# Fold the transposition and splitting of x1 into the start of the retrieval stage, with a reordered prologue for the first head

A Trainium2 kernel in raw Bass, reviewed for correctness before it was run.

## The reference

~~~python
import math
import jax, jax.numpy as jnp
from jax import lax
import numpy as np
D_MODEL = 1024
BATCH = 1
SEQ = 1024
DEPTH = 1
CHUNK = 64
GDN_HEADS = 4
GDN_HEAD_DIM = 128
GDN_WIDTH = GDN_HEADS * GDN_HEAD_DIM
GDN_CONV = 4
SWA_HEADS = 8
SWA_KV_HEADS = 2
SWA_HEAD_DIM = 64
SWA_WIDTH = SWA_HEADS * SWA_HEAD_DIM
SWA_KV_WIDTH = SWA_KV_HEADS * SWA_HEAD_DIM
SWA_WINDOW = 128
SWA_WIN_CHUNKS = SWA_WINDOW // CHUNK
MIX_WIDTH = GDN_WIDTH + SWA_WIDTH
IN_SIZES = (3 * GDN_WIDTH, GDN_WIDTH, GDN_HEADS, GDN_HEADS, SWA_WIDTH, SWA_KV_WIDTH, SWA_KV_WIDTH)
IN_WIDTH = 4 * GDN_WIDTH + 2 * GDN_HEADS + SWA_WIDTH + 2 * SWA_KV_WIDTH
PEER_HEADS = 8
PEER_N_KEYS = 128
PEER_N_EXPERTS = PEER_N_KEYS * PEER_N_KEYS
PEER_QUERY_DIM = 256
PEER_HALF = PEER_QUERY_DIM // 2
PEER_TOPK = 16
PEER_TOKEN_BLOCK = 128
DEEPNORM_ALPHA = (2.0 * DEPTH) ** 0.25
DEEPNORM_BETA = (8.0 * DEPTH) ** -0.25
LN_EPS = 1e-5
RMS_EPS = 1e-6
L2_EPS = 1e-6
kernel_name = 'hybrid_gdn_swa_sink_peer_deepnorm'
def layer_norm(x, g, b):
    xf = x.astype(jnp.float32)
    mu = jnp.mean(xf, -1, keepdims=True)
    var = jnp.mean(jnp.square(xf - mu), -1, keepdims=True)
    y = (xf - mu) * lax.rsqrt(var + LN_EPS) * g.astype(jnp.float32) + b.astype(jnp.float32)
    return y.astype(x.dtype)
def l2_normalize(t):
    t = t.astype(jnp.float32)
    return t * lax.rsqrt(jnp.sum(t * t, -1, keepdims=True) + L2_EPS)
def causal_depthwise_conv(x, w):
    k = w.shape[0]
    return lax.conv_general_dilated(
        x, w[:, None, :].astype(x.dtype), window_strides=(1,), padding=[(k - 1, 0)],
        dimension_numbers=('NWC', 'WIO', 'NWC'), feature_group_count=x.shape[-1])
def gated_delta_rule_chunked(q, k, v, g, beta):
    B, H, S, Dk = q.shape
    Dv = v.shape[-1]
    nc = S // CHUNK
    q = q.reshape(B, H, nc, CHUNK, Dk)
    k = k.reshape(B, H, nc, CHUNK, Dk)
    v = v.reshape(B, H, nc, CHUNK, Dv)
    beta = beta.reshape(B, H, nc, CHUNK)
    gam = jnp.cumsum(g.reshape(B, H, nc, CHUNK), axis=-1)
    pos = jnp.arange(CHUNK)
    incl = pos[:, None] >= pos[None, :]
    decay = jnp.exp(jnp.where(incl, gam[..., :, None] - gam[..., None, :], -jnp.inf))
    strict_decay = jnp.where(pos[:, None] > pos[None, :], decay, 0.0)
    a_mat = beta[..., :, None] * strict_decay * jnp.einsum('bhnid,bhnjd->bhnij', k, k)
    rhs = jnp.concatenate([beta[..., None] * v, (beta * jnp.exp(gam))[..., None] * k], axis=-1)
    sol = lax.linalg.triangular_solve(a_mat, rhs, left_side=True, lower=True, unit_diagonal=True)
    u_v, w = sol[..., :Dv], sol[..., Dv:]
    qk = jnp.einsum('bhnid,bhnjd->bhnij', q, k) * decay
    q_dec = q * jnp.exp(gam)[..., None]
    k_dec = k * jnp.exp(gam[..., -1:] - gam)[..., None]
    chunk_decay = jnp.exp(gam[..., -1])
    def step(state, xs):
        u_v_c, w_c, qk_c, q_c, k_c, d_c = xs
        u = u_v_c - jnp.einsum('bhik,bhkv->bhiv', w_c, state)
        o = jnp.einsum('bhik,bhkv->bhiv', q_c, state) + jnp.einsum('bhij,bhjv->bhiv', qk_c, u)
        state = d_c[..., None, None] * state + jnp.einsum('bhik,bhiv->bhkv', k_c, u)
        return state, o
    xs = tuple(jnp.moveaxis(t, 2, 0) for t in (u_v, w, qk, q_dec, k_dec, chunk_decay))
    state0 = jnp.zeros((B, H, Dk, Dv), jnp.float32)
    _, o = lax.scan(step, state0, xs)
    return jnp.moveaxis(o, 0, 2).reshape(B, H, S, Dv)
def gated_deltanet(qkv, z, b_raw, a_raw, conv_w, a_log, dt_bias, norm_w):
    B, S, _ = qkv.shape
    f32 = jnp.float32
    qkv = jax.nn.silu(causal_depthwise_conv(qkv, conv_w))
    q, k, v = jnp.split(qkv, 3, axis=-1)
    heads = lambda t: t.reshape(B, S, GDN_HEADS, GDN_HEAD_DIM).transpose(0, 2, 1, 3)
    q = l2_normalize(heads(q)) * GDN_HEAD_DIM ** -0.5
    k = l2_normalize(heads(k))
    v = heads(v).astype(f32)
    beta = jax.nn.sigmoid(b_raw.astype(f32)).transpose(0, 2, 1)
    g = (-jnp.exp(a_log.astype(f32)) * jax.nn.softplus(a_raw.astype(f32) + dt_bias.astype(f32))).transpose(0, 2, 1)
    o = gated_delta_rule_chunked(q, k, v, g, beta).transpose(0, 2, 1, 3)
    o = o * lax.rsqrt(jnp.mean(o * o, -1, keepdims=True) + RMS_EPS) * norm_w.astype(f32)
    o = o * jax.nn.silu(z.astype(f32)).reshape(B, S, GDN_HEADS, GDN_HEAD_DIM)
    return o.reshape(B, S, GDN_WIDTH).astype(qkv.dtype)
def sliding_window_sink_attention(q, k, v, sinks):
    B, S, _, D = q.shape
    nc = S // CHUNK
    grp = SWA_HEADS // SWA_KV_HEADS
    qc = q.astype(jnp.float32).reshape(B, nc, CHUNK, SWA_KV_HEADS, grp, D)
    def band(t):
        t = t.astype(jnp.float32).reshape(B, nc, CHUNK, SWA_KV_HEADS, D)
        t = jnp.concatenate([jnp.zeros((B, SWA_WIN_CHUNKS - 1, CHUNK, SWA_KV_HEADS, D), t.dtype), t], axis=1)
        return jnp.concatenate([t[:, i:i + nc] for i in range(SWA_WIN_CHUNKS)], axis=2)
    kb, vb = band(k), band(v)
    key_chunk = jnp.arange(nc)[:, None] - (SWA_WIN_CHUNKS - 1) + jnp.arange(SWA_WIN_CHUNKS)[None, :]
    valid = jnp.repeat(key_chunk >= 0, CHUNK, axis=1)
    s = jnp.einsum('bnqhgd,bnkhd->bnhgqk', qc, kb) * D ** -0.5
    s = jnp.where(valid[None, :, None, None, None, :], s, -jnp.inf)
    sink = sinks.astype(jnp.float32).reshape(1, 1, SWA_KV_HEADS, grp, 1, 1)
    m = jnp.maximum(jnp.max(s, -1, keepdims=True), sink)
    p = jnp.exp(s - m)
    p = p / (jnp.sum(p, -1, keepdims=True) + jnp.exp(sink - m))
    o = jnp.einsum('bnhgqk,bnkhd->bnqhgd', p, vb)
    return o.reshape(B, S, SWA_HEADS * D).astype(q.dtype)
def token_mixer(x, w_in, conv_w, a_log, dt_bias, norm_w, sinks, w_out):
    B, S, _ = x.shape
    proj = x @ w_in
    split_at = np.cumsum(IN_SIZES)[:-1].tolist()
    qkv, z, b_raw, a_raw, sq, sk, sv = jnp.split(proj, split_at, axis=-1)
    gdn = gated_deltanet(qkv, z, b_raw, a_raw, conv_w, a_log, dt_bias, norm_w)
    swa = sliding_window_sink_attention(
        sq.reshape(B, S, SWA_HEADS, SWA_HEAD_DIM),
        sk.reshape(B, S, SWA_KV_HEADS, SWA_HEAD_DIM),
        sv.reshape(B, S, SWA_KV_HEADS, SWA_HEAD_DIM), sinks)
    return jnp.concatenate([gdn, swa], axis=-1) @ w_out
def peer_ffn(x, wq, k1, k2, u, v):
    B, S, D = x.shape
    f32 = jnp.float32
    xt = x.reshape(-1, D)
    n_tok = xt.shape[0]
    q = (xt @ wq).astype(f32).reshape(n_tok, PEER_HEADS, 2, PEER_HALF)
    s1 = jnp.einsum('thd,hnd->thn', q[:, :, 0], k1.astype(f32))
    s2 = jnp.einsum('thd,hnd->thn', q[:, :, 1], k2.astype(f32))
    t1, i1 = lax.top_k(s1, PEER_TOPK)
    t2, i2 = lax.top_k(s2, PEER_TOPK)
    n_cand = PEER_TOPK * PEER_TOPK
    cand_s = (t1[..., :, None] + t2[..., None, :]).reshape(n_tok, PEER_HEADS, n_cand)
    cand_i = (i1[..., :, None] * PEER_N_KEYS + i2[..., None, :]).reshape(n_tok, PEER_HEADS, n_cand)
    top_s, top_pos = lax.top_k(cand_s, PEER_TOPK)
    expert = jnp.take_along_axis(cand_i, top_pos, axis=-1)
    gate = jax.nn.softmax(top_s, axis=-1)
    n_sel = PEER_HEADS * PEER_TOPK
    n_blk = n_tok // PEER_TOKEN_BLOCK
    def expert_block(args):
        xb, eb, gb = args
        h = jnp.einsum('td,ted->te', xb.astype(f32), u[eb].astype(f32))
        a = jax.nn.gelu(h, approximate=False) * gb
        return jnp.einsum('te,ted->td', a, v[eb].astype(f32))
    y = lax.map(expert_block, (xt.reshape(n_blk, PEER_TOKEN_BLOCK, D),
                               expert.reshape(n_blk, PEER_TOKEN_BLOCK, n_sel),
                               gate.reshape(n_blk, PEER_TOKEN_BLOCK, n_sel)))
    return y.reshape(B, S, D).astype(x.dtype)
def setup_inputs(seed: int = 0) -> dict:
    key = jax.random.key(seed)
    ks = jax.random.split(key, 18)
    f32 = jnp.float32
    L = DEPTH
    nrm = lambda k, shape, s: jax.random.normal(k, shape, f32) * s
    x = jax.random.normal(ks[0], (BATCH, SEQ, D_MODEL), f32)
    w_in = nrm(ks[1], (L, D_MODEL, IN_WIDTH), D_MODEL ** -0.5)
    gdn_conv_w = nrm(ks[2], (L, GDN_CONV, 3 * GDN_WIDTH), GDN_CONV ** -0.5)
    gdn_a_log = jnp.log(jax.random.uniform(ks[3], (L, GDN_HEADS), f32, 1.0, 16.0))
    dt = jnp.exp(jax.random.uniform(ks[4], (L, GDN_HEADS), f32, math.log(1e-3), math.log(1e-1)))
    gdn_dt_bias = dt + jnp.log(-jnp.expm1(-dt))
    gdn_norm_w = 1.0 + nrm(ks[5], (L, GDN_HEAD_DIM), 0.02)
    swa_sinks = nrm(ks[6], (L, SWA_HEADS), 0.5)
    w_out = nrm(ks[7], (L, MIX_WIDTH, D_MODEL), DEEPNORM_BETA * MIX_WIDTH ** -0.5)
    ln1_g = 1.0 + nrm(ks[8], (L, D_MODEL), 0.02)
    ln1_b = nrm(ks[9], (L, D_MODEL), 0.02)
    peer_wq = nrm(ks[10], (L, D_MODEL, PEER_HEADS * PEER_QUERY_DIM), D_MODEL ** -0.5)
    peer_k1 = nrm(ks[11], (L, PEER_HEADS, PEER_N_KEYS, PEER_HALF), PEER_HALF ** -0.5)
    peer_k2 = nrm(ks[12], (L, PEER_HEADS, PEER_N_KEYS, PEER_HALF), PEER_HALF ** -0.5)
    peer_u = nrm(ks[13], (L, PEER_N_EXPERTS, D_MODEL), D_MODEL ** -0.5)
    peer_v = nrm(ks[14], (L, PEER_N_EXPERTS, D_MODEL), DEEPNORM_BETA)
    ln2_g = 1.0 + nrm(ks[15], (L, D_MODEL), 0.02)
    ln2_b = nrm(ks[16], (L, D_MODEL), 0.02)
    return {'x': x, 'w_in': w_in, 'gdn_conv_w': gdn_conv_w, 'gdn_a_log': gdn_a_log,
            'gdn_dt_bias': gdn_dt_bias, 'gdn_norm_w': gdn_norm_w, 'swa_sinks': swa_sinks,
            'w_out': w_out, 'ln1_g': ln1_g, 'ln1_b': ln1_b, 'peer_wq': peer_wq,
            'peer_k1': peer_k1, 'peer_k2': peer_k2, 'peer_u': peer_u, 'peer_v': peer_v,
            'ln2_g': ln2_g, 'ln2_b': ln2_b}
def reference(x, w_in, gdn_conv_w, gdn_a_log, gdn_dt_bias, gdn_norm_w, swa_sinks, w_out,
              ln1_g, ln1_b, peer_wq, peer_k1, peer_k2, peer_u, peer_v, ln2_g, ln2_b):
    h = x
    for l in range(DEPTH):
        mix = token_mixer(h, w_in[l], gdn_conv_w[l], gdn_a_log[l], gdn_dt_bias[l], gdn_norm_w[l],
                          swa_sinks[l], w_out[l])
        h = layer_norm(DEEPNORM_ALPHA * h + mix, ln1_g[l], ln1_b[l])
        ffn = peer_ffn(h, peer_wq[l], peer_k1[l], peer_k2[l], peer_u[l], peer_v[l])
        h = layer_norm(DEEPNORM_ALPHA * h + ffn, ln2_g[l], ln2_b[l])
    return h
_drawn_inputs = setup_inputs
def setup_inputs(seed=0):
    import zlib
    import numpy as np
    out = dict(_drawn_inputs(seed))
    spreads = {}
    factors = {'gdn_norm_w': 3.111, 'swa_sinks': 8.0, 'ln2_g': 2.864, 'ln2_b': 2.858}
    for name, (base, spread) in spreads.items():
        noise = np.random.default_rng([zlib.crc32(name.encode()), seed]).standard_normal(out[name].shape)
        drawn = base * np.exp(spread * noise) if base else spread * noise
        out[name] = __import__('jax').numpy.asarray(drawn.astype(out[name].dtype))
    for name, factor in factors.items():
        out[name] = (out[name] * factor).astype(out[name].dtype)
    return out
~~~

## The kernel before

This version passed the check below.

Parts that the change does not touch are left out, as marked.

~~~python
from contextlib import ExitStack, contextmanager
import concourse.bass as bass
import numpy as np
from concourse import mybir
F32 = mybir.dt.float32
F32R = mybir.dt.float32r
U32 = mybir.dt.uint32
ALU = mybir.AluOpType
ACT = mybir.ActivationFunctionType
AX = mybir.AxisListType.X
P = 128
T = 1024
D = 1024
NT = T // P
KC = D // P
GH = 4
AH = 8
AD = 64
N_CH = 16
N_CONV = 12
PH = 8
TOPK = 16
NK = 128
HALF = 512
TG = 64
ALPHA = 2.0 ** 0.25
LN_EPS = 1e-5
RMS_EPS = 1e-6
L2_EPS = 1e-6
MASKED = -1e30
REPLACED = -3e38
TAIL = 4
AHEAD_R = PH + TAIL
NS = 4
TS = NS * P
TD = T - TS
ND = TD // P
AHEAD_G = TD // TG
U_RING, V_RING, Z_RING = 4, 8, 4
WIDE, NARROW = 4, 4
CAND = WIDE * TOPK + (TOPK - WIDE) * NARROW
PHASE = (0, 18, 36, 53, 64)
AHEAD = AHEAD_R + AHEAD_G
LEVELS = 7
C_ID, C_IOTA16, C_EPS, C_ONE, C_N = 0, 128, 144, 148, 149
C_IOTA = C_N
C_TRIU = C_IOTA + 128
C_NEG, C_ONES, C_UNIT, C_LEVEL = C_TRIU + 128, C_TRIU + 256, C_TRIU + 384, C_TRIU + 448
C_ALL = C_LEVEL + (LEVELS - 1) * 64
# ... lines 50 to 81 left out
def stage_semaphores(nc):
    used = []
    def sem(name):
        used.append(nc.alloc_semaphore(name))
# ... lines 86 to 89 left out
def project(nc, sem, io, scr, ba, cst, psum):
    with ExitStack() as ctx:
        def sb(name, shape, dt=F32):
            return ctx.enter_context(nc.sbuf_tensor(name, shape, dt))
        TOK = GH * P + P + 2 * GH
# ... lines 95 to 129 left out
        N_BLK = N_CH + 1
# ... lines 131 to 315 left out
def mix_tokens(nc, sem, io, scr, ba, cst, mats, psum):
    with ExitStack() as ctx:
        def sb(name, shape, dt=F32):
            return ctx.enter_context(nc.sbuf_tensor(name, shape, dt))
# ... lines 320 to 375 left out
        ATT = psum[:, 4:6, :].rearrange("p b k -> p (b k)")
# ... lines 377 to 387 left out
        S = {n: sem(f"m_{n}") for n in names}
        lx, lm, lt, lu, la, lb = (sem(f"level_{n}") for n in ("x", "masked", "t", "u", "t_add", "u_add"))
        LV = LEVELS - 1
# ... lines 391 to 407 left out
        with nc.Block() as block:
# ... lines 409 to 622 left out
            def _(act):
# ... lines 624 to 673 left out
                def body(c, i, s, before, after):
# ... lines 675 to 693 left out
                    act.wait_ge(S["u_mm"], now)
                    nc.scalar.activation(uu[:], bank(1), ACT.Copy).then_inc(S["u_ev"], 1)
                    scale_probs(c, 1)
                    act.wait_ge(S["ods"], now)
# ... lines 698 to 700 left out
                    nc.scalar.activation(rms[:, 0, :], rms[:, 0, :], ACT.Sqrt, scale=1.0 / P,
                                         bias=cst[:, C_EPS + 1:C_EPS + 2]).then_inc(S["oroot"], 1)
                    if before:
                        root(c - 1)
                    if after:
                        begin_u(c + 1)
                    act.wait_ge(S["o_mm"], now)
                    nc.scalar.activation(mixT[s][0][:, GH:, :], bank(4), ACT.Copy).then_inc(S["ma"], 1)
                    act.wait_ge(S["ogT"], now)
                    nc.scalar.activation(mixT[s][0][:, 0:GH, :], bank(1), ACT.Copy).then_inc(S["mg"], 1)
                act.wait_ge(prep["done"], 1)
                ahead(0, 0, 0)
# ... lines 713 to 716 left out
            def _(dve):
# ... lines 718 to 737 left out
                dve.wait_ge(prep["gam"], 1)
                nc.vector.tensor_tensor(small["nkey"][:], lr[:, :, GH:], small["gam"][:], ALU.subtract).then_inc(prep["gam"], 1)
                nc.vector.tensor_tensor(rows[:, :, 1, :], small["gam"][:], lr[:, :, 0:GH], ALU.add)
                nc.vector.tensor_tensor(rows[:, :, 0, :], small["gam"][:], lr[:, :, GH:], ALU.add).then_inc(prep["kdl"], 1)
# ... lines 742 to 755 left out
                def ahead(d, i, s, step):
# ... lines 757 to 769 left out
                    if step == 4:
                        dve.wait_ge(S["dmx"], d + 1)
                        dve.wait_ge(S["kk"], d + 1)
                        nc.vector.tensor_tensor(aq[s][:, 0], bank(1), dm[:, 0], ALU.mult).then_inc(S["aq_a"], 1)
                    if step == 5:
# ... lines 775 to 781 left out
                def softmax_scores(c, s, half):
                    n = 2 * c + half + 1
                    a = slice(4 * half, 4 * half + 4)
                    dve.wait_ge(S["s_mm"], n)
                    nc.vector.scalar_tensor_tensor(sc[:, a, :], ATT.rearrange("p (a k) -> p a k", a=4), AD ** -0.5,
                                                   wm[s][:, :].unsqueeze(1).broadcast_to([P, 4, 2 * P]),
                                                   ALU.mult, ALU.add).then_inc(S["mask"], 1)
                def softmax_max(c, half):
                    n = 2 * c + half + 1
                    a = slice(4 * half, 4 * half + 4)
                    dve.wait_ge(S["mask"], n)
                    nc.vector.tensor_reduce(mx[:, 0, a], sc[:, a, :], AX, ALU.max).then_inc(S["max"], 1)
                    dve.wait_ge(S["max"], n)
                    nc.vector.tensor_tensor(mx[:, 0, a], mx[:, 0, a], sinks[:, a], ALU.max).then_inc(S["mx"], 1)
# ... lines 796 to 824 left out
                def split_wout(k):
                    dve.wait_ge(wout_hi, k + 1)
                    nc.vector.tensor_tensor(wout[1][:, k, :], wout_raw[k % 2][:], wout[0][:, k, :].bitcast(F32),
                                            ALU.subtract).then_inc(wout_lo, 1)
                def body(c, i, s, before, after):
                    now = c + 1
                    dve.wait_ge(tile_in[s][4], 16 * (i + 1))
                    dve.wait_ge(S["tr"], now)
                    nc.vector.tensor_tensor(kd[:], bank(2), per_head("kdec", c), ALU.mult)
                    nc.vector.tensor_tensor(vb[:], bank(3), per_head("beta", c), ALU.mult).then_inc(S["kd"], 1)
# ... lines 835 to 902 left out
                    for name, b, k in (("ma", 4, GH), ("mg", 1, 0)):
                        dve.wait_ge(S[name], now)
                        nc.vector.tensor_tensor(mixT[s][1][:, k:k + GH, :], bank(b), mixT[s][0][:, k:k + GH, :].bitcast(F32),
                                                ALU.subtract).then_inc(S[name + "_lo"], 1)
                for step in range(6):
                    ahead(0, 0, 0, step)
# ... lines 909 to 911 left out
                normalize(last_tile)
            @block.gpsimd
            def _(pool):
                pool.wait_ge(ln_in, 32)
                with pool.Fori(0, NT) as c:
                    pool.wait_ge(S["nrm"], c + 1)
                    nc.gpsimd.tensor_tensor(h1[:], h1[:], lng[:], ALU.mult).then_inc(S["nrm_g"], 1)
                    pool.wait_ge(S["nrm_g"], c + 1)
                    nc.gpsimd.tensor_tensor(h1[:], h1[:], lnb[:], ALU.add).then_inc(S["x1"], 1)
def split_x1(nc, sem, scr, cst, psum, x1s, x1d):
    with ExitStack() as ctx:
        xt = [ctx.enter_context(nc.sbuf_tensor(f"t_x{t}", [P, D], F32)) for t in range(NT)]
        x_in = [sem(f"t_in{t}") for t in range(NT)]
        tr = [sem(f"t_tr{s}") for s in range(2)]
        hi = [sem(f"t_hi{s}") for s in range(2)]
        lo = [sem(f"t_lo{s}") for s in range(2)]
        ps = [psum[:, 2 * s:2 * s + 2, :].rearrange("p b (k t) -> p (b k) t", t=P) for s in range(2)]
        def part(t, which):
            x1, first = (x1s, 0) if t < NS else (x1d, NS)
            return x1[which][:, :, (t - first) * P:(t - first + 1) * P]
        with nc.Block() as block:
            @block.sync
            def _(sp):
                for t in range(NT):
                    sp.dma_start(xt[t][:], scr["x1"][t * P:(t + 1) * P, :]).then_inc(x_in[t], 16)
            @block.tensor
            def _(pe):
                for t in range(NT):
                    s = t % 2
                    pe.wait_ge(x_in[t], 16)
                    pe.wait_ge(lo[s], t // 2)
                    for k in range(KC):
                        last = nc.tensor.transpose(ps[s][:, k, :], xt[t][:, k * P:(k + 1) * P], cst[:, C_ID:C_ID + P])
                    last.then_inc(tr[s], 1)
            @block.scalar
            def _(act):
                for t in range(NT):
                    act.wait_ge(tr[t % 2], t // 2 + 1)
                    nc.scalar.activation(part(t, 0), ps[t % 2], ACT.Copy).then_inc(hi[t % 2], 1)
            @block.vector
            def _(dve):
                for t in range(NT):
                    dve.wait_ge(hi[t % 2], t // 2 + 1)
                    nc.vector.tensor_tensor(part(t, 1), ps[t % 2], part(t, 0).bitcast(F32),
                                            ALU.subtract).then_inc(lo[t % 2], 1)
def retrieve(nc, sem, io, scr, cst, psum, x1s, x1d, hold, key1, key2, gate):
    with ExitStack() as ctx:
        def sb(name, shape, dt=F32):
            return ctx.enter_context(nc.sbuf_tensor(name, shape, dt))
        wr = [sb(f"r_w{s}", [P, KC, P]) for s in range(2)]
        wh = [sb(f"r_wh{s}", [P, KC, P], F32R) for s in range(2)]
        wl = [sb(f"r_wl{s}", [P, KC, P], F32R) for s in range(2)]
        qT = [hold[:, 8 + s, :] for s in range(2)]
        kk = [sb(f"r_kk{s}", [P, NK]) for s in range(2)]
# ... lines 966 to 976 left out
        gsum = sb("r_gsum", [P, NT])
        psh = sb("r_psh", [P, NT, TOPK])
        pick = [hold[:, 4 + 2 * s:6 + 2 * s, :].rearrange("p a (t k j) -> p (a t) k j", k=TOPK, j=TOPK) for s in range(2)]
        ur = sb("r_ur", [P, KC, P])
        uh = [sb(f"r_uh{v}", [P, KC, P], F32R) for v in range(2)]
        ul = [sb(f"r_ul{v}", [P, KC, P], F32R) for v in range(2)]
        act_out = [sb(f"r_gelu{n}", [P, HALF]) for n in range(2)]
        q_ps = [psum[:, 2 * s:2 * s + 2, :] for s in range(2)]
        s_ps = psum[:, 4:6, :]
        tick = sem("r_tick")
        w_in = [sem(f"r_w_in{s}") for s in range(2)]
        w_hi = [sem(f"r_w_hi{s}") for s in range(2)]
        w_lo = [sem(f"r_w_lo{s}") for s in range(2)]
        q_mm = [sem(f"r_q_mm{s}") for s in range(2)]
        q_ev = [sem(f"r_q_ev{s}") for s in range(2)]
        s_mm = [sem(f"r_s_mm{s}") for s in range(2)]
        s_ev = [sem(f"r_s_ev{s}") for s in range(2)]
        u_in, u_hi, u_lo = sem("r_u_in"), sem("r_u_hi"), sem("r_u_lo")
        h_mm = [sem(f"r_h_mm{n}") for n in range(2)]
# ... lines 996 to 1011 left out
        with nc.Block() as block:
            @block.sync
            def _(sp):
                def load_u(b):
                    sp.wait_ge(u_lo, b)
                    sp.dma_start(ur[:], io["uT"][b]).then_inc(u_in, 16)
                def store_hidden(b):
                    sp.wait_ge(gelu[b % 2], b // 2 + 1)
                    sp.dma_start(scr["hidden"][b], act_out[b % 2][:]).then_inc(h_out[b % 2], 16)
                def head(h):
                    for s in range(2):
                        sp.wait_ge(w_lo[s], h)
                        sp.dma_start(wr[s][:], io["wq"][2 * h + s]).then_inc(w_in[s], 16)
                    load_u(h)
                    for s in range(2):
                        sp.wait_ge(s_mm[s], h)
                        sp.dma_start(kk[s][:], io["keysT"][2 * h + s]).then_inc(kk_in[s], 16)
                head(0)
                for h in range(1, PH):
                    head(h)
                    store_hidden(h - 1)
                load_u(PH)
                store_hidden(PH - 1)
                for b in range(PH + 1, AHEAD_R):
                    load_u(b)
                    if b > PH + 1:
                        store_hidden(b - 2)
                for b in range(AHEAD_R - 2, AHEAD_R):
                    store_hidden(b)
                for n in range(2):
                    sp.wait_ge(h_out[n], 16 * AHEAD_R // 2)
            @block.tensor
            def _(pe):
                def query(h, s):
                    pe.wait_ge(w_hi[s], h + 1)
                    pe.wait_ge(w_lo[s], h + 1)
                    pe.wait_ge(q_ev[s], h)
                    for n, x1 in enumerate((x1s, x1d)):
                        for k in range(KC):
                            nc.tensor.matmul(q_ps[s][:, n, :], wh[s][:, k, :], x1[0][:, k, :], start=(k == 0), stop=False)
                            nc.tensor.matmul(q_ps[s][:, n, :], wh[s][:, k, :], x1[1][:, k, :], start=False, stop=False)
                            last = nc.tensor.matmul(q_ps[s][:, n, :], wl[s][:, k, :], x1[0][:, k, :], start=False,
                                                    stop=(k == KC - 1))
                    last.then_inc(q_mm[s], 1)
                def hidden(b, part):
                    v = b % 2
                    if part == 0:
                        pe.wait_ge(u_hi, b + 1)
                        pe.wait_ge(u_lo, b + 1)
                        pe.wait_ge(gelu[v], b // 2)
                    for k in range(part * KC // 2, (part + 1) * KC // 2):
                        nc.tensor.matmul(psum[:, 6 + v, :], uh[v][:, k, :], x1d[0][:, k, :], start=(k == 0), stop=False)
                        nc.tensor.matmul(psum[:, 6 + v, :], uh[v][:, k, :], x1d[1][:, k, :], start=False, stop=False)
                        last = nc.tensor.matmul(psum[:, 6 + v, :], ul[v][:, k, :], x1d[0][:, k, :], start=False,
                                                stop=(k == KC - 1))
                    if part == 1:
                        last.then_inc(h_mm[v], 1)
                def score(h, s):
                    pe.wait_ge(q_ev[s], h + 1)
                    pe.wait_ge(kk_in[s], 16 * (h + 1))
                    pe.wait_ge(s_ev[1 - s], h + s)
                    for t in range(NT):
                        last = nc.tensor.matmul(s_ps[:, t // 4, (t % 4) * P:(t % 4 + 1) * P],
                                                qT[s][:, t * P:(t + 1) * P], kk[s][:], start=True, stop=True)
                    last.then_inc(s_mm[s], 1)
                for h in range(PH):
                    query(h, 0)
                    query(h, 1)
                    hidden(h, 0)
                    score(h, 0)
                    hidden(h, 1)
                    score(h, 1)
                for b in range(PH, AHEAD_R):
                    for part in range(2):
                        hidden(b, part)
            @block.scalar
            def _(act):
                def weights(h):
                    for s in range(2):
                        act.wait_ge(w_in[s], 16 * (h + 1))
                        act.wait_ge(q_mm[s], h)
                        nc.scalar.activation(wh[s][:], wr[s][:], ACT.Copy).then_inc(w_hi[s], 1)
                def split_u(b, v):
                    act.wait_ge(u_in, 16 * (b + 1))
                    act.wait_ge(h_mm[v], b // 2)
                    nc.scalar.activation(uh[v][:], ur[:], ACT.Copy).then_inc(u_hi, 1)
                def activate(b):
                    v = b % 2
                    act.wait_ge(h_mm[v], b // 2 + 1)
                    act.wait_ge(h_out[v], 16 * (b // 2))
                    nc.scalar.activation(act_out[v][:], psum[:, 6 + v, :], ACT.Gelu).then_inc(gelu[v], 1)
                def scores(h, v, more=True):
                    for s in range(2):
                        act.wait_ge(q_mm[s], h + 1)
                        act.wait_ge(s_mm[s], h)
                        nc.scalar.activation(qT[s][:], q_ps[s].rearrange("p b t -> p (b t)"), ACT.Copy).then_inc(q_ev[s], 1)
                    if more:
                        weights(h + 1)
                    split_u(h + 1, 1 - v)
                    for s in range(2):
                        if s == 1:
                            activate(h)
                        act.wait_ge(s_mm[s], h + 1)
                        act.wait_ge(half_done[s], h)
                        nc.scalar.activation(sc[s].rearrange("p t n -> p (t n)"),
                                             s_ps.rearrange("p b n -> p (b n)"), ACT.Copy).then_inc(s_ev[s], 1)
                def picks(h):
                    for s in range(2):
                        act.wait_ge(p_diff[s], h + 1)
                        nc.scalar.activation(pick[s][:], pick[s][:], ACT.Square).then_inc(p_square, 1)
                        act.wait_ge(p_square, 2 * h + s + 1)
                        nc.scalar.activation(pick[s][:], pick[s][:], ACT.Relu, scale=-1.0,
                                             bias=cst[:, C_ONE:C_ONE + 1]).then_inc(p_match[s], 1)
                def gates(h):
                    act.wait_ge(g_sub, h + 1)
                    nc.scalar.activation(ex[:], ex[:], ACT.Exp).then_inc(g_exp, 1)
                weights(0)
                split_u(0, 0)
                scores(0, 0)
                scores(1, 1)
                gates(0)
                def steady(h, v, more=True):
                    picks(h - 1)
                    scores(h + 1, v, more)
                    gates(h)
                for i in range(PH // 2 - 2):
                    steady(2 * i + 1, 0)
                    steady(2 * i + 2, 1)
# ... lines 1140 to 1152 left out
            def _(dve):
                def split_u(b, v):
                    dve.wait_ge(u_hi, b + 1)
                    nc.vector.tensor_tensor(ul[v][:], ur[:], uh[v][:].bitcast(F32), ALU.subtract).then_inc(u_lo, 1)
                def head(i, v, more=True):
                    h = 2 * i + v
                    for s in range(2):
                        n = 2 * h + s
                        wait_apart(dve, tick, s_ev[s], h + 1)
                        for t in range(NT):
                            last = nc.vector.max(top[s][:, t, 0:8], sc[s][:, t, :])
# ... lines 1164 to 1170 left out
                        last.then_inc(half_done[s], 1)
                        wait_apart(dve, tick, mr, n + 1)
                        for t in range(NT):
                            last = nc.vector.max(top[s][:, t, 8:16], rest[:, t, :])
                        last.then_inc(mx2, 1)
                        wait_apart(dve, tick, mx2, n + 1)
                        for t in range(NT):
                            last = nc.vector.max_index(idx[s][:, t, 8:16], top[s][:, t, 8:16], rest[:, t, :])
                        last.then_inc(mi1, 1)
                    dve.wait_ge(mi1, 2 * h + 2)
                    dve.wait_ge(picked_all[v], i)
                    for s in range(2):
                        nc.vector.tensor_copy(idf[v][s][:], idx[s][:])
                    nc.vector.tensor_tensor(cand[:, :, 0:WIDE * TOPK].rearrange("p t (a b) -> p t a b", a=WIDE),
                                            top[0][:, :, 0:WIDE].unsqueeze(3).broadcast_to([P, NT, WIDE, TOPK]),
                                            top[1][:, :, :].unsqueeze(2).broadcast_to([P, NT, WIDE, TOPK]),
                                            ALU.add).then_inc(c_new, 1)
                    nc.vector.tensor_tensor(cand[:, :, WIDE * TOPK:].rearrange("p t (a b) -> p t a b", b=NARROW),
                                            top[0][:, :, WIDE:].unsqueeze(3).broadcast_to([P, NT, TOPK - WIDE, NARROW]),
# ... lines 1190 to 1216 left out
                    nc.vector.tensor_tensor(ex[:], best[:], best[:, :, 0:1].broadcast_to([P, NT, TOPK]),
                                            ALU.subtract).then_inc(g_sub, 1)
                    dve.wait_ge(p_bits, h + 1)
                    nc.vector.tensor_copy(pf[v][0][:], pab[0][:])
# ... lines 1221 to 1230 left out
                    nc.vector.scalar_tensor_tensor(psh[:], pf[v][0][:], float(TOPK), psh[:], ALU.mult, ALU.min).then_inc(p_first, 1)
                    dve.wait_ge(p_first, h + 1)
                    nc.vector.tensor_tensor(pf[v][1][:], pf[v][1][:], psh[:], ALU.subtract).then_inc(p_ready[v], 1)
                    dve.wait_ge(g_sum, h + 1)
                    nc.vector.reciprocal(gsum[:], gsum[:]).then_inc(g_rec, 1)
                    dve.wait_ge(g_rec, h + 1)
                    nc.vector.tensor_tensor(gate[:, :, ts(h * TOPK, TOPK)], ex[:],
                                            gsum[:, :].unsqueeze(2).broadcast_to([P, NT, TOPK]),
                                            ALU.mult).then_inc(g_out, 1)
                split_u(1, 1)
                for i in range(PH // 2 - 1):
                    for v in range(2):
                        head(i, v)
                head(PH // 2 - 1, 0)
                head(PH // 2 - 1, 1, more=False)
                flat = pick[1].rearrange("p t k j -> p (t k) j")
                dve.wait_ge(p_ready[1], PH // 2)
                dve.wait_ge(picked_all[0], PH // 2)
                nc.vector.tensor_tensor(
                    flat, pf[1][1].rearrange("p t k -> p (t k)").unsqueeze(2).broadcast_to([P, NT * TOPK, TOPK]),
                    cst[:, C_IOTA16:C_IOTA16 + TOPK].unsqueeze(1).broadcast_to([P, NT * TOPK, TOPK]),
                    ALU.subtract).then_inc(p_diff[1], 1)
                split_u(AHEAD_R - 1, 1)
                dve.wait_ge(p_match[1], PH)
# ... lines 1255 to 1264 left out
            def _(pool):
                def weights(h):
                    for s in range(2):
                        pool.wait_ge(w_hi[s], h + 1)
                        nc.gpsimd.tensor_tensor(wl[s][:], wr[s][:], wh[s][:].bitcast(F32), ALU.subtract).then_inc(w_lo[s], 1)
                def split_u(b, v):
                    pool.wait_ge(u_hi, b + 1)
                    nc.gpsimd.tensor_tensor(ul[v][:], ur[:], uh[v][:].bitcast(F32), ALU.subtract).then_inc(u_lo, 1)
                def picks(h, v, i, halves=2):
                    ranks = cst[:, C_IOTA16:C_IOTA16 + TOPK].unsqueeze(1).broadcast_to([P, NT * TOPK, TOPK])
                    pool.wait_ge(p_ready[v], i + 1)
                    pool.wait_ge(pool_step, 10 * h)
                    for s in range(halves):
                        nc.gpsimd.tensor_tensor(
                            pick[s].rearrange("p t k j -> p (t k) j"),
                            pf[v][s].rearrange("p t k -> p (t k)").unsqueeze(2).broadcast_to([P, NT * TOPK, TOPK]),
                            ranks, ALU.subtract).then_inc(p_diff[s], 1)
                    for s, dst in enumerate((key1, key2)[:halves]):
                        n = 10 * h + 5 * s
# ... lines 1284 to 1293 left out
                        nc.gpsimd.tensor_tensor(dst[:, :, ts(h * TOPK, TOPK)], pick[s][:, :, :, 0],
                                                pick[s][:, :, :, 1], ALU.add).then_inc(pool_step, 1)
                    pool.wait_ge(pool_step, 10 * h + 5 * halves)
                    pool.sem_inc(picked_all[v], 1)
                weights(0)
# ... lines 1299 to 1308 left out
def index_picks(nc, sem, scr, cst, psum, key1, key2, gate, xs, pickT, id_u, id_v, gate_s):
    with ExitStack() as ctx:
        idf = ctx.enter_context(nc.sbuf_tensor("i_idf", [P, NS, P], F32))
# ... lines 1312 to 1315 left out
        with nc.Block() as block:
            @block.sync
            def _(sp):
                for t in range(NS):
                    sp.dma_start(xs[:, t, :], scr["x1"][t * P:(t + 1) * P, :]).then_inc(x_in, 16)
                sp.wait_ge(x_in, 16 * NS)
            @block.tensor
            def _(pe):
# ... lines 1324 to 1327 left out
                for t in range(ND):
                    if t >= 2:
                        pe.wait_ge(tr_ev, t - 1)
                    for n, src in enumerate((key1, key2, gate)):
                        last = nc.tensor.transpose(psum[:, t % 2, n * P:(n + 1) * P], src[:, NS + t, :], ident)
                    last.then_inc(tr, 1)
            @block.scalar
            def _(act):
                for t in range(ND):
                    act.wait_ge(tr, t + 1)
                    nc.scalar.activation(pickT[:, 3, t * P:(t + 1) * P], psum[:, t % 2, 2 * P:3 * P], ACT.Copy, scale=-1.0)
                    nc.scalar.activation(pickT[:, 0:3, t * P:(t + 1) * P],
                                         psum[:, t % 2, 0:3 * P].rearrange("p (n t) -> p n t", n=3),
                                         ACT.Copy).then_inc(tr_ev, 1)
            @block.vector
            def _(dve):
# ... lines 1344 to 1350 left out
def build_gates(nc, sem, io, scr, cst, psum, x1d, hold, pickT, id_u, hs):
    with ExitStack() as ctx:
        def sb(name, shape, dt=F32):
            return ctx.enter_context(nc.sbuf_tensor(name, shape, dt))
        R = 16
        R_ACT = 5
        STEPS = TD // R
        PER = TG // R
        U_STEP = P // STEPS
# ... lines 1360 to 1382 left out
        with nc.Block() as block:
# ... lines 1384 to 1411 left out
            def _(dve):
                def split_u(b):
                    dve.wait_ge(u_hi, b + 1)
                    nc.vector.tensor_tensor(ul[:], ur[:], uh[:].bitcast(F32), ALU.subtract).then_inc(u_lo, 1)
                def dot_rows(k0, k1):
                    for k in range(k0, k1):
# ... lines 1418 to 1447 left out
            def _(act):
# ... lines 1449 to 1465 left out
                for b in range(TD // TG):
                    act.wait_ge(u_in, 16 * (b + 1))
                    act.wait_ge(h_mm, b)
                    nc.scalar.activation(uh[:], ur[:], ACT.Copy).then_inc(u_hi, 1)
                    act.wait_ge(stored[b % 2], 16 * (b // 2))
                    for r in range(PER):
                        q = PER * b + r
                        for n in range(4):
                            act.wait_ge(mm[q % 2], (q // 2) * 4 + n + 1)
                            nc.scalar.activation(gt[b % 2][:, :, r * R + 4 * n:r * R + 4 * n + 4].rearrange("p k t -> p t k"),
                                                 psum[:, n, :].rearrange("p (t k) -> p t k", t=4),
                                                 ACT.Copy).then_inc(evac[n], 1)
                        if q + 2 < STEPS:
                            hot(q + 2)
# ... lines 1480 to 1507 left out
def experts(nc, sem, io, scr, cst, psum, x1d, hold, id_u, id_v, gate_s, hs, out):
    with ExitStack() as ctx:
        def sb(name, shape, dt=F32):
            return ctx.enter_context(nc.sbuf_tensor(name, shape, dt))
        NG = NK // 2
        SHORT = AHEAD // 2
        Q = 2 * ND
        U_SLOTS, V_SLOTS = 8, 4
# ... lines 1516 to 1573 left out
        STEPS = 32 * (NS - 1)
        sums = spread(PHASE[NS - 1] + 0.25, PHASE[NS], P, U_SLOTS)
        sum_ring = u_ring[1:] + v_ring
        S_RING = len(sum_ring)
# ... lines 1578 to 1581 left out
        with nc.Block() as block:
# ... lines 1583 to 1725 left out
            def _(act):
                def split_u(g, j):
                    act.wait_ge(u_in[j], 16 * (g + 1))
                    act.wait_ge(h_mm[j], g - SHORT)
                    nc.scalar.activation(uh[j][:], ur[j][:], ACT.Copy).then_inc(u_hi[j], 1)
                def split_v(g, j):
                    act.wait_ge(v_in[j], 16 * (g + 1))
                    if g >= 2:
                        act.wait_ge(y_mm, Q * (g - 1))
                    nc.scalar.activation(vh[g % 2][j][:], vr[:], ACT.Copy).then_inc(v_hi[j], 1)
                def split_a(g, j):
                    act.wait_ge(a_mul[j], g + 1)
                    if g >= 2:
                        act.wait_ge(y_mm, Q * (g - 1))
                    nc.scalar.activation(ah[g % 2][j][:], av[j][:], ACT.Copy).then_inc(a_hi[j], 1)
                def activate(g, j):
                    act.wait_ge(h_mm[j], g - SHORT + 1)
                    act.wait_ge(a_lo[j], g)
                    nc.scalar.activation(av[j][:], psum[:, j, :], ACT.Gelu).then_inc(gelu[j], 1)
                def centre(n):
                    if n >= Z_RING:
                        act.wait_ge(weighted, n - Z_RING + 1)
                    nc.scalar.activation(centres[:, 4 * (n % Z_RING):4 * (n % Z_RING) + 4, 0], aT.rearrange("p (j i) -> p j i", j=4)[:, :, n % 32],
                                         ACT.Copy).then_inc(centred, 1)
                def root_of(t):
                    act.wait_ge(aggr, t + 1)
                    nc.scalar.activation(root[:, t:t + 1], mv[:, t, 1:2], ACT.Sqrt,
                                         bias=cst[:, C_EPS:C_EPS + 1]).then_inc(rooted, 1)
                def normalize(t):
                    act.wait_ge(shifted, t + 1)
# ... lines 1756 to 1758 left out
                for g in range(NG):
# ... lines 1760 to 1766 left out
                    for j in range(2):
# ... lines 1768 to 1772 left out
                        if j == 0 and starts is not None and starts < NS - 1:
                            act.wait_ge(s_turned, starts + 1)
                            nc.scalar.activation(aT[:], psum[:, 6, 0:P], ACT.Copy).then_inc(s_ready, 1)
                            act.wait_ge(s_ready, starts + 1)
                            for n in steps_of[g]:
# ... lines 1778 to 1789 left out
            def _(dve):
                def split_u(g, j):
                    dve.wait_ge(u_hi[j], g - SHORT + 1)
                    nc.vector.tensor_tensor(ul[j][:], ur[j][:], uh[j][:].bitcast(F32), ALU.subtract).then_inc(u_lo[j], 1)
                def split_v(g, j):
                    dve.wait_ge(v_hi[j], g + 1)
                    nc.vector.tensor_tensor(vl[g % 2][j][:], vr[:], vh[g % 2][j][:].bitcast(F32),
                                            ALU.subtract).then_inc(v_lo[j], 1)
                def weigh(g, j):
                    dve.wait_ge(g_in, 16 * (g + 1))
# ... lines 1800 to 1808 left out
                def split_a(g, j):
                    dve.wait_ge(a_hi[j], g + 1)
                    nc.vector.tensor_tensor(al[g % 2][j][:], av[j][:], ah[g % 2][j][:].bitcast(F32),
                                            ALU.subtract).then_inc(a_lo[j], 1)
                def gather(g, q0, q1):
                    for q in range(q0, q1):
# ... lines 1815 to 1924 left out
def build(nc, io, out):
    with ExitStack() as ctx:
        def sb(scope, name, shape, dt=F32):
            return scope.enter_context(nc.sbuf_tensor(name, shape, dt))
        scr = {
            "ch": nc.dram_tensor("s_ch", (N_CH, P, T), F32).ap(),
            "rows": nc.dram_tensor("s_rows", (NT, 2 * GH * P), F32).ap(),
            "sk": nc.dram_tensor("s_sk", (P, P + T), F32).ap(),
            "sv": nc.dram_tensor("s_sv", (P + T, P), F32).ap(),
            "z": nc.dram_tensor("s_z", (T, GH * P), F32).ap(),
            "x1": nc.dram_tensor("s_x1", (T, D), F32).ap(),
            "hidden": nc.dram_tensor("s_hidden", (AHEAD, P, TD), F32).ap(),
            "G": nc.dram_tensor("s_G", (NK // 2, P, TD // TG, 2, TG), F32).ap(),
        }
        psum = ctx.enter_context(nc.psum_tensor("psum", [P, 8, HALF], F32))
        cst = sb(ctx, "cst", [P, C_N])
        cst_in = ctx.enter_context(nc.semaphore("cst_in"))
        with nc.Block() as block:
            @block.sync
            def _(sp):
                sp.dma_start(cst[:], io["consts"][:, 0:C_N]).then_inc(cst_in, 16)
                sp.wait_ge(cst_in, 16)
        with ExitStack() as mixer:
            ba = sb(mixer, "ba", [P, NT, 2 * GH])
            with stage_semaphores(nc) as sem:
                project(nc, sem, io, scr, ba, cst, psum)
            mats = sb(mixer, "mats", [P, C_ALL - C_TRIU])
            with nc.Block() as block:
                @block.sync
                def _(sp):
                    sp.dma_start(mats[:], io["consts"][:, C_TRIU:]).then_inc(cst_in, 16)
                    sp.wait_ge(cst_in, 32)
            with stage_semaphores(nc) as sem:
                mix_tokens(nc, sem, io, scr, ba, cst, mats, psum)
        x1d = [sb(ctx, f"x1d_{n}", [P, KC, TD], F32R) for n in ("hi", "lo")]
        id_u = sb(ctx, "id_u", [P, NS, P], U32)
        id_v = sb(ctx, "id_v", [P, TS], U32)
        gate_s = sb(ctx, "gate_s", [P, NS, P])
        hs = sb(ctx, "hidden_s", [P, NS, P])
        hold = sb(ctx, "hold", [P, NS + V_RING, D])
        pickT = hold[:, NS:NS + 2, :].rearrange("p a d -> p (a d)").rearrange("p (n t) -> p n t", n=4)
        with ExitStack() as sparse:
            x1s = [sb(sparse, f"x1s_{n}", [P, KC, TS], F32R) for n in ("hi", "lo")]
            with stage_semaphores(nc) as sem:
                split_x1(nc, sem, scr, cst, psum, x1s, x1d)
            key1, key2, gate = (sb(sparse, n, [P, NT, PH * TOPK]) for n in ("key1", "key2", "gate"))
            with stage_semaphores(nc) as sem:
                retrieve(nc, sem, io, scr, cst, psum, x1s, x1d, hold, key1, key2, gate)
            with stage_semaphores(nc) as sem:
                index_picks(nc, sem, scr, cst, psum, key1, key2, gate, hold[:, 0:NS, :], pickT, id_u, id_v, gate_s)
        with stage_semaphores(nc) as sem:
            build_gates(nc, sem, io, scr, cst, psum, x1d, hold, pickT, id_u, hs)
        with stage_semaphores(nc) as sem:
            experts(nc, sem, io, scr, cst, psum, x1d, hold, id_u, id_v, gate_s, hs, out)
def layout(inputs):
# ... lines 1980 to 2004 left out
def kernel(**inputs):
# ... lines 2006 to 2009 left out
    io = {k[3:]: nc.dram_tensor(k, v.shape, mybir.dt.from_np(v.dtype), kind="ExternalInput").ap()
          for k, v in arrays.items()}
    out = nc.dram_tensor("out", (1, T, D), F32, kind="ExternalOutput").ap()
# ... lines 2013 to 2016 left out
~~~

## The change

The separate stage that loads x1, transposes it and splits it into high and low parts is removed, and its work becomes the opening of `retrieve`. The tiles land in rows of `hold` that are not yet needed, and three two-bank PSUM buffers rotate between TensorE, ScalarE and VectorE. The first head's weight loads and half of its query matmuls then overlap the remaining transposes and splits. The first scores are produced early so that VectorE can begin its top-k sooner, with its one early expert split moved behind the first half.

~~~diff
--- before.py
+++ after.py
@@ -917,44 +917,8 @@
                     pool.wait_ge(S["nrm"], c + 1)
                     nc.gpsimd.tensor_tensor(h1[:], h1[:], lng[:], ALU.mult).then_inc(S["nrm_g"], 1)
                     pool.wait_ge(S["nrm_g"], c + 1)
                     nc.gpsimd.tensor_tensor(h1[:], h1[:], lnb[:], ALU.add).then_inc(S["x1"], 1)
-def split_x1(nc, sem, scr, cst, psum, x1s, x1d):
-    with ExitStack() as ctx:
-        xt = [ctx.enter_context(nc.sbuf_tensor(f"t_x{t}", [P, D], F32)) for t in range(NT)]
-        x_in = [sem(f"t_in{t}") for t in range(NT)]
-        tr = [sem(f"t_tr{s}") for s in range(2)]
-        hi = [sem(f"t_hi{s}") for s in range(2)]
-        lo = [sem(f"t_lo{s}") for s in range(2)]
-        ps = [psum[:, 2 * s:2 * s + 2, :].rearrange("p b (k t) -> p (b k) t", t=P) for s in range(2)]
-        def part(t, which):
-            x1, first = (x1s, 0) if t < NS else (x1d, NS)
-            return x1[which][:, :, (t - first) * P:(t - first + 1) * P]
-        with nc.Block() as block:
-            @block.sync
-            def _(sp):
-                for t in range(NT):
-                    sp.dma_start(xt[t][:], scr["x1"][t * P:(t + 1) * P, :]).then_inc(x_in[t], 16)
-            @block.tensor
-            def _(pe):
-                for t in range(NT):
-                    s = t % 2
-                    pe.wait_ge(x_in[t], 16)
-                    pe.wait_ge(lo[s], t // 2)
-                    for k in range(KC):
-                        last = nc.tensor.transpose(ps[s][:, k, :], xt[t][:, k * P:(k + 1) * P], cst[:, C_ID:C_ID + P])
-                    last.then_inc(tr[s], 1)
-            @block.scalar
-            def _(act):
-                for t in range(NT):
-                    act.wait_ge(tr[t % 2], t // 2 + 1)
-                    nc.scalar.activation(part(t, 0), ps[t % 2], ACT.Copy).then_inc(hi[t % 2], 1)
-            @block.vector
-            def _(dve):
-                for t in range(NT):
-                    dve.wait_ge(hi[t % 2], t // 2 + 1)
-                    nc.vector.tensor_tensor(part(t, 1), ps[t % 2], part(t, 0).bitcast(F32),
-                                            ALU.subtract).then_inc(lo[t % 2], 1)
 def retrieve(nc, sem, io, scr, cst, psum, x1s, x1d, hold, key1, key2, gate):
     with ExitStack() as ctx:
         def sb(name, shape, dt=F32):
             return ctx.enter_context(nc.sbuf_tensor(name, shape, dt))
@@ -982,8 +946,15 @@
         ul = [sb(f"r_ul{v}", [P, KC, P], F32R) for v in range(2)]
         act_out = [sb(f"r_gelu{n}", [P, HALF]) for n in range(2)]
         q_ps = [psum[:, 2 * s:2 * s + 2, :] for s in range(2)]
         s_ps = psum[:, 4:6, :]
+        xt = [hold[:, t, :] for t in range(NT)]
+        x_ps = [psum[:, 2 + 2 * s:4 + 2 * s, :].rearrange("p b (k t) -> p (b k) t", t=P) for s in range(3)]
+        x_in = [sem(f"r_x_in{t}") for t in range(NT)]
+        x_tr, x_hi, x_lo = sem("r_x_tr"), sem("r_x_hi"), sem("r_x_lo")
+        def part(t, which):
+            x1, first = (x1s, 0) if t < NS else (x1d, NS)
+            return x1[which][:, :, (t - first) * P:(t - first + 1) * P]
         tick = sem("r_tick")
         w_in = [sem(f"r_w_in{s}") for s in range(2)]
         w_hi = [sem(f"r_w_hi{s}") for s in range(2)]
         w_lo = [sem(f"r_w_lo{s}") for s in range(2)]
@@ -1025,9 +996,21 @@
                     load_u(h)
                     for s in range(2):
                         sp.wait_ge(s_mm[s], h)
                         sp.dma_start(kk[s][:], io["keysT"][2 * h + s]).then_inc(kk_in[s], 16)
-                head(0)
+                def load_x(t):
+                    sp.dma_start(xt[t], scr["x1"][t * P:(t + 1) * P, :]).then_inc(x_in[t], 16)
+                for t in range(4):
+                    load_x(t)
+                sp.dma_start(wr[0][:], io["wq"][0]).then_inc(w_in[0], 16)
+                load_x(4)
+                load_x(5)
+                sp.dma_start(wr[1][:], io["wq"][1]).then_inc(w_in[1], 16)
+                load_x(6)
+                load_x(7)
+                load_u(0)
+                for s in range(2):
+                    sp.dma_start(kk[s][:], io["keysT"][s]).then_inc(kk_in[s], 16)
                 for h in range(1, PH):
                     head(h)
                     store_hidden(h - 1)
                 load_u(PH)
@@ -1041,19 +1024,29 @@
                 for n in range(2):
                     sp.wait_ge(h_out[n], 16 * AHEAD_R // 2)
             @block.tensor
             def _(pe):
-                def query(h, s):
-                    pe.wait_ge(w_hi[s], h + 1)
-                    pe.wait_ge(w_lo[s], h + 1)
-                    pe.wait_ge(q_ev[s], h)
-                    for n, x1 in enumerate((x1s, x1d)):
+                def turn(t):
+                    pe.wait_ge(x_in[t], 16)
+                    if t >= 3:
+                        pe.wait_ge(x_lo, t - 2)
+                    for k in range(KC):
+                        last = nc.tensor.transpose(x_ps[t % 3][:, k, :], xt[t][:, k * P:(k + 1) * P], cst[:, C_ID:C_ID + P])
+                    last.then_inc(x_tr, 1)
+                def query(h, s, halves=(0, 1)):
+                    if 0 in halves:
+                        pe.wait_ge(w_hi[s], h + 1)
+                        pe.wait_ge(w_lo[s], h + 1)
+                        pe.wait_ge(q_ev[s], h)
+                    for n in halves:
+                        x1 = (x1s, x1d)[n]
                         for k in range(KC):
                             nc.tensor.matmul(q_ps[s][:, n, :], wh[s][:, k, :], x1[0][:, k, :], start=(k == 0), stop=False)
                             nc.tensor.matmul(q_ps[s][:, n, :], wh[s][:, k, :], x1[1][:, k, :], start=False, stop=False)
                             last = nc.tensor.matmul(q_ps[s][:, n, :], wl[s][:, k, :], x1[0][:, k, :], start=False,
                                                     stop=(k == KC - 1))
-                    last.then_inc(q_mm[s], 1)
+                    if 1 in halves:
+                        last.then_inc(q_mm[s], 1)
                 def hidden(b, part):
                     v = b % 2
                     if part == 0:
                         pe.wait_ge(u_hi, b + 1)
@@ -1073,9 +1066,24 @@
                     for t in range(NT):
                         last = nc.tensor.matmul(s_ps[:, t // 4, (t % 4) * P:(t % 4 + 1) * P],
                                                 qT[s][:, t * P:(t + 1) * P], kk[s][:], start=True, stop=True)
                     last.then_inc(s_mm[s], 1)
-                for h in range(PH):
+                for t in range(6):
+                    turn(t)
+                pe.wait_ge(x_lo, NS)
+                query(0, 0, (0,))
+                turn(6)
+                turn(7)
+                pe.wait_ge(x_lo, 7)
+                query(0, 1, (0,))
+                pe.wait_ge(x_lo, NT)
+                query(0, 0, (1,))
+                score(0, 0)
+                query(0, 1, (1,))
+                hidden(0, 0)
+                score(0, 1)
+                hidden(0, 1)
+                for h in range(1, PH):
                     query(h, 0)
                     query(h, 1)
                     hidden(h, 0)
                     score(h, 0)
@@ -1085,10 +1093,10 @@
                     for part in range(2):
                         hidden(b, part)
             @block.scalar
             def _(act):
-                def weights(h):
-                    for s in range(2):
+                def weights(h, sides=(0, 1)):
+                    for s in sides:
                         act.wait_ge(w_in[s], 16 * (h + 1))
                         act.wait_ge(q_mm[s], h)
                         nc.scalar.activation(wh[s][:], wr[s][:], ACT.Copy).then_inc(w_hi[s], 1)
                 def split_u(b, v):
@@ -1124,11 +1132,34 @@
                                              bias=cst[:, C_ONE:C_ONE + 1]).then_inc(p_match[s], 1)
                 def gates(h):
                     act.wait_ge(g_sub, h + 1)
                     nc.scalar.activation(ex[:], ex[:], ACT.Exp).then_inc(g_exp, 1)
-                weights(0)
+                def high(t):
+                    act.wait_ge(x_tr, t + 1)
+                    nc.scalar.activation(part(t, 0), x_ps[t % 3], ACT.Copy).then_inc(x_hi, 1)
+                for t in range(4):
+                    high(t)
+                weights(0, (0,))
+                high(4)
+                high(5)
+                weights(0, (1,))
+                high(6)
+                high(7)
                 split_u(0, 0)
-                scores(0, 0)
+                act.wait_ge(q_mm[0], 1)
+                nc.scalar.activation(qT[0][:], q_ps[0].rearrange("p b t -> p (b t)"), ACT.Copy).then_inc(q_ev[0], 1)
+                act.wait_ge(s_mm[0], 1)
+                nc.scalar.activation(sc[0].rearrange("p t n -> p (t n)"),
+                                     s_ps.rearrange("p b n -> p (b n)"), ACT.Copy).then_inc(s_ev[0], 1)
+                act.wait_ge(q_mm[1], 1)
+                nc.scalar.activation(qT[1][:], q_ps[1].rearrange("p b t -> p (b t)"), ACT.Copy).then_inc(q_ev[1], 1)
+                weights(1, (0,))
+                act.wait_ge(s_mm[1], 1)
+                nc.scalar.activation(sc[1].rearrange("p t n -> p (t n)"),
+                                     s_ps.rearrange("p b n -> p (b n)"), ACT.Copy).then_inc(s_ev[1], 1)
+                weights(1, (1,))
+                split_u(1, 1)
+                activate(0)
                 scores(1, 1)
                 gates(0)
                 def steady(h, v, more=True):
                     picks(h - 1)
@@ -1176,8 +1207,10 @@
                         wait_apart(dve, tick, mx2, n + 1)
                         for t in range(NT):
                             last = nc.vector.max_index(idx[s][:, t, 8:16], top[s][:, t, 8:16], rest[:, t, :])
                         last.then_inc(mi1, 1)
+                        if n == 0:
+                            split_u(1, 1)
                     dve.wait_ge(mi1, 2 * h + 2)
                     dve.wait_ge(picked_all[v], i)
                     for s in range(2):
                         nc.vector.tensor_copy(idf[v][s][:], idx[s][:])
@@ -1236,9 +1269,11 @@
                     dve.wait_ge(g_rec, h + 1)
                     nc.vector.tensor_tensor(gate[:, :, ts(h * TOPK, TOPK)], ex[:],
                                             gsum[:, :].unsqueeze(2).broadcast_to([P, NT, TOPK]),
                                             ALU.mult).then_inc(g_out, 1)
-                split_u(1, 1)
+                for t in range(NT):
+                    dve.wait_ge(x_hi, t + 1)
+                    nc.vector.tensor_tensor(part(t, 1), x_ps[t % 3], part(t, 0).bitcast(F32), ALU.subtract).then_inc(x_lo, 1)
                 for i in range(PH // 2 - 1):
                     for v in range(2):
                         head(i, v)
                 head(PH // 2 - 1, 0)
@@ -1964,10 +1999,8 @@
         hold = sb(ctx, "hold", [P, NS + V_RING, D])
         pickT = hold[:, NS:NS + 2, :].rearrange("p a d -> p (a d)").rearrange("p (n t) -> p n t", n=4)
         with ExitStack() as sparse:
             x1s = [sb(sparse, f"x1s_{n}", [P, KC, TS], F32R) for n in ("hi", "lo")]
-            with stage_semaphores(nc) as sem:
-                split_x1(nc, sem, scr, cst, psum, x1s, x1d)
             key1, key2, gate = (sb(sparse, n, [P, NT, PH * TOPK]) for n in ("key1", "key2", "gate"))
             with stage_semaphores(nc) as sem:
                 retrieve(nc, sem, io, scr, cst, psum, x1s, x1d, hold, key1, key2, gate)
             with stage_semaphores(nc) as sem:
~~~

## The check

The check is the build for the chip, then a run in the instruction-level simulator with its race detector on. The run must end, and the outputs must be finite and agree with the reference within bounds. The ways it can end:

A. it passes
B. a data race: two accesses to the same memory (SBUF, PSUM or DRAM) that nothing orders, a PSUM bank conflict among them
C. a semaphore race: a wait that different increments can meet, or an increment or clear that is not ordered with a wait and can change what the wait sees
D. deadlock or hang: instructions wait on each other for ever, whether the build finds the cycle, the simulator stops, or the run times out
E. NaN or inf turns up in an output or on the way
F. wrong values: finite, but they differ from the reference by more than the check allows
G. a read of memory that was never written or still holds another tile's data, or an access out of bounds
H. the build refuses the kernel: no space, an operand or instruction that the hardware rules do not allow, or a check of the builder such as low-precision accumulation
I. the chip stops the program with an error

## The review, before the run

**PSUM reuse, the riskiest part.** `x_ps` covers banks 2–3, 4–5 and 6–7. These overlap `q_ps[1]` (2–3), `s_ps` (4–5) and the hidden banks (6, 7).
- Tile t reuses the buffer of tile t−3. `pe.wait_ge(x_lo, t - 2)` means that tile t−3 has been subtracted, and VectorE waited on `x_hi` first, so both readers are done.
- The last users are tile 6 in banks 2–3, tile 7 in 4–5 and tile 5 in 6–7.
- `query(0, 0, (0,))` writes bank 0, which no tile uses.
- `query(0, 1, (0,))` writes bank 2 after `pe.wait_ge(x_lo, 7)`, which includes tile 6.
- `score(0, 0)` writes 4–5 and `hidden(0, 0)` writes 6, both after `pe.wait_ge(x_lo, NT)`.
- While ScalarE reads tile t+1 and VectorE tile t, they are in different bank pairs. ScalarE drains `q_ps[0]` while TensorE is held in `score(0, 0)` on `q_ev[0]`. It drains `s_ps` while TensorE is in bank 3 or 6, and `score(0, 1)` waits for `s_ev[0]` at 1.

**x1 operands.** The first query halves read only `x1s`, after `x_lo` reaches `NS` = 4. The second halves and `hidden` read `x1d` after 8. `x_lo` carries the ScalarE writes transitively.

**`hold`.** x1 occupies rows 0–7, `qT` rows 8–9, and `pick` reuses rows 4–7. Pool writes `pick` only after `p_ready`, which VectorE signals after its loop to `x_hi` = 8, so every transpose has finished. `sc`, `rest` and `cand` may also live in `hold`, since their declarations are not shown. ScalarE writes `sc` after `s_mm`, and VectorE writes the others after its x1 loop, so either placement is ordered. `index_picks` reloads rows 0–3 in a later block.

**Counts.** Each of the eight `x_in` semaphores gets one 16. `x_tr`, `x_hi` and `x_lo` each have one producing engine and reach 8. For head 0, `w_in`, `kk_in` and `u_in` get the same single increments as `head(0)` gave. `q_mm[s]` is raised only by the call containing half 1, so once per side.

**`u_lo`, raised by Pool and VectorE.** VectorE's increment for b=1 needs `u_hi` = 2. That needs `load_u(1)`, which SP issues only after `u_lo` ≥ 1. VectorE's b=2 likewise needs `load_u(2)` after `u_lo` ≥ 2. The increments stay ordered. `if n == 0` fires once, since the `head` calls are unrolled by Python.

**Deadlock walk.**
- SP's prologue has no blocking wait.
- ScalarE reaches `high(6)` after `weights(0, (1,))`. TensorE reaches `turn(6)` after Pool's first `wl[0]`, which needs only `w_hi[0]`.
- ScalarE then waits `q_mm[0]`, `s_mm[0]`, `q_mm[1]`, `s_mm[1]`, in the order in which TensorE produces them.
- `weights(1, ...)` needs `w_in` = 32, which SP issues after `w_lo` = 1.
- `split_u(1, 1)` on ScalarE needs `load_u(1)`, hence Pool's first split, and nothing from VectorE after its x1 loop. VectorE waits for it only after consuming `s_ev[0]`.
- `hidden(1, 0)` needs `u_lo` = 2, which comes after VectorE's first half. That half depends on no later TensorE work.

**Least trusted place.** Pool's order after `weights(0)` is not shown. `hidden(0, 0)` precedes `score(0, 1)`, and `weights(1, (1,))` on ScalarE now follows that score. If Pool ran `weights(1)` before `split_u(0, 0)`, Pool would wait on `w_hi[1]` = 2 while TensorE waited on `u_lo` = 1, and the stage would hang. The earlier ScalarE order (weights 0, u 0, weights 1, u 1) makes the mirrored Pool order by far the likeliest, and that order is safe.

**Reuse of weights, names and space.** `wh[0]` is overwritten after `q_mm[0]` ≥ 1, and `wl[0]` after the resulting `w_hi[0]` = 2. TensorE's loop variable `part` shadows the new helper only inside functions that do not call it. No SBUF is added, and the stage gains eleven semaphores.

**Numerics.** Transposes, splits, accumulation order within each bank and all dtypes are unchanged.

Chances: A 88%, B 3%, C 2%, D 4%, E 0.5%, F 1%, G 0.5%, H 1%, I 0%.
Forecast: A

## The result

The version passed the check. It also gave the right result on a Trainium2 chip.

## Which parts matter

Each of these was run through the same check:

- the change without its part at lines 921 to 956 (from `def split_x1(nc, sem, scr, cst, psum, x1s, x1d):`) of the kernel before: passed the check

## Why

The change merges a stage into the start of `retrieve`, so the orderings the old block boundary gave must now come from semaphores. Each one that the printed code lets a reader trace does.

**Three PSUM buffers against the query banks.** `x_ps` covers banks 2–3, 4–5 and 6–7, with tile t in pair t mod 3. `turn` waits `pe.wait_ge(x_lo, t - 2)` from t = 3 on, so tile t−3 has been subtracted. VectorE had waited on `x_hi` first, so both readers are done. The final tiles are 5 in banks 6–7, 6 in 2–3 and 7 in 4–5.
- `query(0, 0, (0,))` writes bank 0, which no tile uses.
- `query(0, 1, (0,))` writes bank 2 after `pe.wait_ge(x_lo, 7)`, which includes tile 6. With 6 in that line, TensorE could write bank 2 while tile 6 was still being read (not run).
- `score(0, 0)` and `hidden(0, 0)` follow `pe.wait_ge(x_lo, NT)`.

The Trainium skill's page "PSUM — Partial Sum Buffer" says that two engines meeting in one bank and quadrant collide even at different columns. Whole banks, not the columns in use, are therefore the unit to count.

**x1 before its readers.** The first query halves read `x1s`, tiles 0–3, after `pe.wait_ge(x_lo, NS)`. The second halves read `x1d` after `x_lo` = 8. Moving `query(0, 0, (1,))` above that last wait would let it read tile 7 before it is written (not run).

**Eight loads in flight.** `x_in = [sem(f"r_x_in{t}") for t in range(NT)]` gives each DMA its own semaphore. The skill's page "DMA: Bandwidth & Descriptors" says that with one shared count, a later transfer's partial increments can satisfy a wait for an earlier one. One semaphore waited at 16·(t+1) would have that weakness (not run).

**The moved `split_u(1, 1)` on VectorE.** It needs `u_hi` = 2. ScalarE's second `u_hi` increment stands after all its `high` calls and after its wait on `s_mm[1]`. In VectorE's stream the x1 loop comes first, then the first half of head 0, then `split_u(1, 1)` under `if n == 0:`. Had the split stayed ahead of the x1 loop, VectorE would wait for `u_hi` there. ScalarE's increment needs `high(7)`, and TensorE's `turn(3)` needs `x_lo` ≥ 1 from the loop VectorE had not reached, so all three would stop (not run). Placed after the loop but before `head`, it would delay the first top-k and not hang, by reading.

**The unrolled first head.** The prologue drops the waits of `scores(0, 0)` on `s_mm[s]` and `half_done[s]` only where the threshold is 0; the wait on `h_out[v]` stays inside `activate(0)`. It keeps `q_mm`, `s_mm` and `h_mm` at 1. `score(0, 1)` waits `s_ev[0]` ≥ 1, and `score(1, 0)` waits `s_ev[1]` ≥ 1, so neither of head 0's two score sets in `s_ps` is overwritten before ScalarE has drained it.

**`hold` as landing space.** `pick` takes rows 4–7 only after `p_ready`. VectorE signals `p_ready` after its x1 loop, by which time all transposes are complete.

**What the evidence does not settle.** The run with one part left out keeps the old `split_x1` function, which nothing calls any more. Its pass tests none of the orderings above. Pool's full order and the placement of `sc`, `rest` and `cand` are not printed; the passing run shows that they work, not why. No run weakened a wait, so the slips above are conclusions from reading.

## On a chip

The simulator pass alone would leave open whether real engine timing exposes a bank collision or an early DMA wait. The version is also reported to give the right result on a Trainium2 chip, which is evidence against both for the timing seen there. Nothing shown says how many chip runs were made.

## The review in hindsight

The forecast was right. The deciding step was the bank arithmetic: it worked out that tiles 5, 6 and 7 sit last in banks 6–7, 2–3 and 4–5, and matched each against the first new writer and its `x_lo` threshold. The second was the deadlock walk, which showed that VectorE's moved `split_u(1, 1)` depends on ScalarE work that needs nothing later from VectorE.

It named Pool's order after `weights(0)` as the least trusted place and gave the exact order that would hang. Those lines are left out, so leaving 4% on D was reasonable; the pass rules that order out.

There are two small gaps, neither of which changes the verdict. It covers ScalarE's first drain of `s_ps` but does not spell out the second, where TensorE runs on into head 1. The line that closes it is `pe.wait_ge(s_ev[1 - s], h + s)`, which at h = 1, s = 0 requires `s_ev[1]` ≥ 1. It also counts one 16 on each `x_in` without saying that separate semaphores are what make eight loads in flight safe.

## What to carry to other kernels

When a stage is folded into the next one, list the last user of each PSUM bank pair and check that the wait before the first new writer counts past that user. Count by bank, since the PSUM skill page says that different columns of one bank and quadrant still collide. When a step moves within one engine's stream, follow what its wait needs back through the other engines and confirm that nothing there depends on work now placed after it. Where DMAs in flight are waited for one by one, give each its own semaphore.
